# A change to a kernel

A Trainium2 kernel in raw Bass. Each change is traced through the code before it is run; then its result is given, and at the end why.

## The inputs

From the reference program:

~~~python
D_MODEL = 1024
BATCH = 1
SEQ = 256
DEPTH = 2
N_MIXERS = 2
N_HEADS = 16
HEAD_DIM = 64
NSA_KV_GROUPS = 4
NSA_Q_PER_GROUP = N_HEADS // NSA_KV_GROUPS
CMP_BLOCK = 32
CMP_STRIDE = 16
CMP_HIDDEN = 256
SEL_BLOCK = 64
SEL_TOPK = 16
SEL_Q_CHUNK = 64
WINDOW = 512
Q_BLOCK = 128
NUM_BUCKETS = 32
MAX_DISTANCE = 128
D_FF = 2816
RMS_EPS = 1e-6
NEG_INF = -1e30
FORCED_SCORE = 1e9
Q_DIM = N_HEADS * HEAD_DIM
KV_DIM = NSA_KV_GROUPS * HEAD_DIM
NSA_IN_DIM = Q_DIM + 6 * KV_DIM + 3 * N_HEADS
FOX_IN_DIM = 3 * Q_DIM + N_HEADS
N_NSA_LAYERS = (DEPTH + 1) // 2
N_FOX_LAYERS = DEPTH // 2
kernel_name = "nsa_fox_macaron_sandwich_hybrid"
_drawn_inputs = setup_inputs
def setup_inputs(seed: int = 0) -> dict:
    key = jax.random.key(seed)
    ks = jax.random.split(key, 16)
    nrm = lambda k, shape, fan_in: jax.random.normal(k, shape, jnp.float32) * (fan_in ** -0.5)
    dh = HEAD_DIM
    return {
        "x": jax.random.normal(ks[0], (BATCH, SEQ, D_MODEL), jnp.float32),
        "norm_g": 1.0 + 0.05 * jax.random.normal(ks[1], (DEPTH, 6, D_MODEL), jnp.float32),
        "ffn_w_gate": nrm(ks[2], (DEPTH, 2, D_MODEL, D_FF), D_MODEL),
        "ffn_w_up": nrm(ks[3], (DEPTH, 2, D_MODEL, D_FF), D_MODEL),
        "ffn_w_down": nrm(ks[4], (DEPTH, 2, D_FF, D_MODEL), D_FF),
        "rel_bias": 0.5 * jax.random.normal(ks[5], (NUM_BUCKETS, N_HEADS), jnp.float32),
        "nsa_w_in": nrm(ks[6], (N_NSA_LAYERS, D_MODEL, NSA_IN_DIM), D_MODEL),
        "nsa_cmp_pe": 0.1 * jax.random.normal(ks[7], (N_NSA_LAYERS, 2, CMP_BLOCK, dh), jnp.float32),
        "nsa_cmp_w1": nrm(ks[8], (N_NSA_LAYERS, 2, CMP_BLOCK * dh, CMP_HIDDEN), CMP_BLOCK * dh),
        "nsa_cmp_b1": 0.01 * jax.random.normal(ks[9], (N_NSA_LAYERS, 2, CMP_HIDDEN), jnp.float32),
        "nsa_cmp_w2": nrm(ks[10], (N_NSA_LAYERS, 2, CMP_HIDDEN, dh), CMP_HIDDEN),
        "nsa_w_out": nrm(ks[11], (N_NSA_LAYERS, Q_DIM, D_MODEL), Q_DIM),
        "fox_w_in": nrm(ks[12], (N_FOX_LAYERS, D_MODEL, FOX_IN_DIM), D_MODEL),
        "fox_b_f": 2.0 + 0.1 * jax.random.normal(ks[13], (N_FOX_LAYERS, N_HEADS), jnp.float32),
        "fox_w_out": nrm(ks[14], (N_FOX_LAYERS, Q_DIM, D_MODEL), Q_DIM),
    }
def setup_inputs(seed=0):
    import zlib
    import numpy as np
    out = dict(_drawn_inputs(seed))
    spreads = {}
    factors = {'nsa_cmp_b1': 6.62, 'fox_b_f': 30.544}
    for name, (base, spread) in spreads.items():
        noise = np.random.default_rng([zlib.crc32(name.encode()), seed]).standard_normal(out[name].shape)
        drawn = base * np.exp(spread * noise) if base else spread * noise
        out[name] = __import__('jax').numpy.asarray(drawn.astype(out[name].dtype))
    for name, factor in factors.items():
        out[name] = (out[name] * factor).astype(out[name].dtype)
    return out
~~~

## The kernel

This version passes the check below. Parts that the changes do not touch are left out, as marked.

~~~python
from contextlib import ExitStack
import numpy as np
import concourse.bass as bass
from concourse import mybir
F32 = mybir.dt.float32
F32R = mybir.dt.float32r
ALU = mybir.AluOpType
ACT = mybir.ActivationFunctionType
AX = mybir.AxisListType
P = 128
D = 1024
S = 256
KT = D // P
TT = S // P
FF = 2816
UC = 256
NCH = FF // UC
H = 16
DH = 64
G = 4
CB, CS = 32, 16
NC = (S - CB) // CS + 1
CP = 32
HID = 256
NB = 32
NEG = -1e30
EPS = 1e-6
RING = 3
IDLE_START, IDLE_BOUNDARY = 8, 7
LAG = 3
PB = LAG + 1
SCORES = S + P
KINDS = ["ffn", "nsa", "ffn", "ffn", "fox", "ffn"]
UNITS = {"ffn": 3 * NCH, "nsa": 14, "fox": 16}
U0 = [sum(UNITS[k] for k in KINDS[:s]) for s in range(len(KINDS))]
NUNITS = sum(UNITS[k] for k in KINDS)
NSUB = len(KINDS)
FFN_OF = {0: 0, 2: 1, 3: 2, 5: 3}
WHICH = [(0, 0), None, (0, 1), (1, 0), None, (1, 1)]
NORM = [(0, 0), (0, 2), (0, 4), (1, 0), (1, 2), (1, 4)]
C_ID, C_J, C_MASK, C_VALID, C_A1, C_A2, C_R, C_NEG, C_SEL = 0, 128, 256, 512, 514, 530, 546, 548, 564
C_END = 564 + P
GWC = 48 + 2 * H
def t5_bucket(rel):
    n = np.maximum(rel, 0)
    nf = np.maximum(n, 1).astype(np.float32)
    large = 16 + (np.log(nf / np.float32(16)) / np.float32(np.log(8.0)) * np.float32(16)).astype(np.int32)
    return np.where(n < 16, n, np.minimum(large, NB - 1))
# ... lines 49 to 64 left out
    def onehot(rel):
        o = np.zeros((NB + 1, len(rel)), np.float32)
        o[np.where(rel < 0, NB, t5_bucket(rel)), np.arange(len(rel))] = 1.0
        return o
    return c, onehot(S - 1 - np.arange(SCORES))
def trunk(nc, x, norm_g, w_gate, w_up, w_down, rel_bias, nsa_in, cmp_pe, cmp_w1, cmp_b1, cmp_w2,
          nsa_out, fox_in, fox_bf, fox_out, consts, onehots, out, scratch):
    with ExitStack() as ctx:
        def sb(name, shape, dt=F32):
            return ctx.enter_context(nc.sbuf_tensor(name, shape, dt))
        def sem(name):
            return ctx.enter_context(nc.semaphore(name))
        raw = sb("raw", [P, RING, 2048])
        whi = sb("whi", [P, RING, 2048], F32R)
        wlo = sb("wlo", [P, RING, 2048], F32R)
        res = sb("res", [P, TT, D])
        xhi = sb("xhi", [P, KT, S], F32R)
        xlo = sb("xlo", [P, KT, S], F32R)
        hhi = sb("hhi", [P, 2, S], F32R)
        hlo = sb("hlo", [P, 2, S], F32R)
        work = sb("work", [P, 4 * SCORES])
        silu_sb = work[:, 0:512]
        prod_sb = work[:, 512:1024]
        g_pre = sb("g_pre", [P, D])
        g_post = sb("g_post", [P, D])
        normed = sb("normed", [P, TT, D])
        prob = [v.rearrange("p (a n) -> p a n", a=2) for v in
                (work[:, 0:2 * SCORES], work[:, 2 * SCORES:4 * SCORES], normed[:, 0, 0:2 * SCORES], normed[:, 1, 0:2 * SCORES])]
        big = sb("big", [P, 4096])
        skew = big[:, :].rearrange("p (h n) -> p h n", h=H)
        w1 = big[:, :].rearrange("p (k n) -> p k n", k=16)
        kF = big[:, 0:2048].rearrange("p (k n) -> p k n", k=KT)
        vF = big[:, 2048:4096].rearrange("p (t n) -> p t n", t=TT)
        bias = sb("bias", [P, H, S])
        kcv = work[:, 0:1024].rearrange("p (r g t) -> p r g t", r=2, g=2)
        kN = sb("kN", [P, 2, 2, S])
# ... lines 101 to 125 left out
        smallT = sb("smallT", [P, 36])
        vrev = sb("vrev", [H, SCORES])
# ... lines 128 to 150 left out
        ps = ctx.enter_context(nc.psum_tensor("ps", [P, 8, 512], F32))
        ident = cst[:, C_ID:C_ID + P]
        YB, GB, UB, OB, MB = 0, 4, 5, 6, 7
        raw_in = [sem(f"raw_in{i}") for i in range(RING)]
        w_hi, w_lo, unit_done = sem("w_hi"), sem("w_lo"), sem("unit_done")
        res_in = [sem("res0_in"), sem("res1_in")]
        ident_in, first_hi = sem("ident_in"), sem("first_hi")
        second_hi = sem("second_hi")
        cst_in, gw_in, small_in = sem("cst_in"), sem("gw_in"), sem("small_in")
        tab_in, oh_in, w2_in, bf_in = sem("tab_in"), sem("oh_in"), sem("w2_in"), sem("bf_in")
        gpre_in, gpost_in = sem("gpre_in"), sem("gpost_in")
        half_set = sem("half_set")
        sumsq, mean_ready, rstd_ready = sem("sumsq"), sem("mean_ready"), sem("rstd_ready")
        y_ready, yg_ready, res_ready, normed_ready = (
            sem("y_ready"), sem("yg_ready"), sem("res_ready"), sem("normed_ready"))
        res_half, half_sumsq, half_mean = sem("res_half"), sem("half_sumsq"), sem("half_mean")
        xT_ready, xhi_ready, xlo_ready = sem("xT_ready"), sem("xhi_ready"), sem("xlo_ready")
        silu_ready, prod_ready, hhi_ready, hlo_ready = sem("silu_ready"), sem("prod_ready"), sem("hhi_ready"), sem("hlo_ready")
        prodT_mm = sem("prodT_mm")
        ghi_ready, glo_ready = sem("ghi_ready"), sem("glo_ready")
        pre_mm, pre_evac = sem("pre_mm"), sem("pre_evac")
        vrev_out, skew_in = sem("vrev_out"), sem("skew_in")
        bias_mm, bias_ready = sem("bias_mm"), sem("bias_ready")
        proj_ready = sem("proj_ready")
        w1_in = [sem("w1k_in"), sem("w1v_in")]
        pairs_in = [sem("pairsk_in"), sem("pairsv_in")]
        kx_in = sem("kx_in")
        gates_mm, gate_exp, gate_step, gate_ready, gateT_mm = sem("gates_mm"), sem("gate_exp"), sem("gate_step"), sem("gate_ready"), sem("gateT_mm")
        kcmp_zero = sem("kcmp_zero")
        flat_ready, hid_mm, hid_ready, hidR_zero, hidR_ready = sem("flat_ready"), sem("hid_mm"), sem("hid_ready"), sem("hidR_zero"), sem("hidR_ready")
        cmp_mm, cmp_ready = sem("cmp_mm"), sem("cmp_ready")
        sc_mm, sc_step, sc_logits, sc_exp = sem("sc_mm"), sem("sc_step"), sem("sc_logits"), sem("sc_exp")
# ... lines 183 to 193 left out
        STAGES = {"nsa": H, "fox": H // 2}
        def norm_index(s, post, t):
            if s == 0 and not post:
                return t
            if s == NSUB - 1 and post:
                return 4 * s + 2 + t
            return (4 * s + 2 + 2 * t) if post else (4 * s - 1 + 2 * t)
        def G_(u0, c):
            return u0 if isinstance(c, int) and c == 0 else u0 - 1 + 3 * c
        def wait_output(engine, s, t):
            if t == 0:
                engine.wait_ge(y_ready, s + 1)
            else:
                engine.wait_ge(unit_done, U0[s] + UNITS[KINDS[s]])
        block = ctx.enter_context(nc.Block())
        @block.sync
        def _(sp):
            def load(u, uses, view, src):
                if not (isinstance(u, int) and u < RING):
                    sp.wait_ge(w_lo, u - RING + 1)
                dst = raw[:, view[0], :].rearrange("p (a n) -> p a n", a=view[1])
                sp.dma_start(dst, src).then_inc(raw_in[view[0]], 16)
            def load_cols(u, slot, w, c0):
                load(u, None, (slot, KT), w[:, bass.ds(c0, UC)].rearrange("(k p) n -> p k n", p=P))
            def load_rows(u, slot, w, r0):
                load(u, None, (slot, 2), w[bass.ds(r0, UC), :].rearrange("(k p) n -> p k n", p=P))
            def load_small():
                sp.dma_start(cst[:, P:C_END], consts[:, P:C_END]).then_inc(cst_in, 16)
                sp.dma_start(pairs[0:NB + 1, 0:SCORES], onehots).then_inc(oh_in, 16)
                sp.dma_start(tab[0:NB, :], rel_bias).then_inc(tab_in, 16)
                sp.dma_start(tab[NB:NB + 1, :], consts[NB:NB + 1, C_NEG:C_NEG + H]).then_inc(tab_in, 16)
# ... lines 225 to 233 left out
            def load_x(t):
                sp.dma_start(res[:, t, :], x[0, t * P:(t + 1) * P, :]).then_inc(res_in[t], 16)
# ... lines 236 to 283 left out
            def between_sublayers(s):
                for t in range(TT):
                    rstd_of(s, 1, t)
                    if s + 1 < NSUB:
                        rstd_of(s + 1, 0, t)
            def load_gain(s, post):
                i, n = NORM[s]
                dst, signal = (g_post, gpost_in) if post else (g_pre, gpre_in)
                if s > 0:
                    pool.wait_ge(yg_ready if post else normed_ready, TT * s if post else 2 * TT * s)
                pool.dma_start(dst[:, :], bass.AP(norm_g.tensor, (i * 6 + n + post) * D, [[0, P], [1, D]])).then_inc(signal, 16)
            def scale_probs(n):
                b = n % PB
                pool.wait_ge(fac_ready, n + 1)
                for a in range(2):
                    for t, (c0, c1) in enumerate(((0, P), (P, SCORES))):
                        p_ = prob[b][:, a, c0:c1]
                        last = nc.gpsimd.tensor_scalar(p_, p_, fac[:, b, a, t:t + 1], 1.0, ALU.mult, ALU.mult)
                last.then_inc(prob_ready, 1)
# ... lines 303 to 318 left out
            def pair_tokens(kv):
                pool.wait_ge(proj_ready, kv + 3)
                if kv:
                    pool.wait_ge(flat_ready, 1)
                for a in range(2):
                    src = kcv[64 * a:64 * a + 64, kv, :, :]
                    pool.dma_start(pairsv[0:64, a:G:2, :], src).then_inc(pairs_in[kv], 16)
                    pool.dma_start(pairsv[64:128, a:G:2, 0:S - 1], src[:, :, 1:S]).then_inc(pairs_in[kv], 16)
# ... lines 327 to 356 left out
        def _(act):
            def hi(u, slot, uses):
                act.wait_ge(raw_in[slot], 16 * uses)
                if not (isinstance(u, int) and u < RING):
                    act.wait_ge(unit_done, u - RING + 1)
                nc.scalar.activation(whi[:, slot, :], raw[:, slot, :], ACT.Copy).then_inc(w_hi, 1)
            def hi_static(u):
                if u < NUNITS:
                    hi(u, u % RING, u // RING + 1)
            def square(s, post, t):
                i = norm_index(s, post, t)
                if post:
                    src = ps[:, YB + 2 * t:YB + 2 * t + 2, :]
                    wait_output(act, s, t)
                elif s == 0:
                    src = res[:, t, :].rearrange("p (a n) -> p a n", a=2)
                    act.wait_ge(res_in[t], 16)
                if i >= 1:
                    act.wait_ge(sumsq, i)
                if not post and s > 0:
                    j = TT * (s - 1) + t
                    act.wait_ge(res_half, j + 1)
                    nc.scalar.activation(ps[:, OB, :], res[:, t, 0:512], ACT.Square, accum_out=ss_half[:, j:j + 1]).then_inc(half_sumsq, 1)
                    act.wait_ge(res_ready, j + 1)
                    nc.scalar.activation(ps[:, MB, :], res[:, t, 512:1024], ACT.Square, accum_out=ss[:, i:i + 1]).then_inc(sumsq, 1)
                    return
                nc.scalar.activation(ps[:, OB:OB + 2, :], src, ACT.Square, accum_out=ss[:, i:i + 1]).then_inc(sumsq, 1)
            def split_x(s, t):
                for b in range(2):
                    i = 4 * s + 2 * t + b
                    act.wait_ge(xT_ready, i + 1)
                    src = ps[:, GB + 2 * t + b, :].rearrange("p (k n) -> p k n", k=4)
                    nc.scalar.activation(xhi[:, 4 * b:4 * b + 4, t * P:(t + 1) * P], src, ACT.Copy).then_inc(xhi_ready, 1)
            def silu(f, u0, c, first=False):
                act.wait_ge(unit_done, G_(u0, c) + 1)
                if not (isinstance(c, int) and c == 0 and f == 0):
                    act.wait_ge(prod_ready, NCH * f + c)
                nc.scalar.activation(silu_sb, ps[:, GB, :], ACT.Silu).then_inc(silu_ready, 1)
            def hidden_hi(f, c, dst=hhi):
                if isinstance(c, int) and c == 0:
                    act.wait_ge(prodT_mm, f + 1)
                    src = ps[:, MB, :]
                else:
                    act.wait_ge(prod_ready, NCH * f + c + 1)
                    src = prod_sb
                nc.scalar.activation(dst[:, 0:2, :], src.rearrange("p (a n) -> p a n", a=2), ACT.Copy).then_inc(hhi_ready, 1)
            def ffn(s):
                f, u0 = FFN_OF[s], U0[s]
                def chunk(c):
                    r = u0 // RING + c
                    dyn = not isinstance(c, int)
                    def split(k):
                        if dyn or u0 + 3 * c + k < NUNITS:
                            hi(u0 + k + 3 * c, (u0 + k) % RING, (u0 + k) // RING + 1 + c)
                    hidden_hi(f, c - 1)
                    split(1)
                    silu(f, u0, c)
                    split(2)
                    split(3)
                hi_static(u0 + 2)
                silu(f, u0, 0)
                hi_static(u0 + 3)
                chunk(1)
                if s == 0:
                    act.wait_ge(gw_in, 16 * 3)
                    nc.scalar.activation(ghi[:, :, :], gw, ACT.Copy).then_inc(ghi_ready, 1)
                    chunk(2)
                    chunk(3)
                    for k in range(8):
                        act.wait_ge(bias_mm, k + 1)
                        nc.scalar.activation(bias[:, 2 * k:2 * k + 2, :], ps[:, OB + k % 2, :].rearrange("p (a n) -> p a n", a=2),
                                             ACT.Copy).then_inc(bias_ready, 1)
                with act.Fori(4 if s == 0 else 2, NCH - 1) as c:
                    chunk(c)
                hidden_hi(f, NCH - 2)
                hi_static(u0 + 31)
                silu(f, u0, NCH - 1)
                hi_static(u0 + 32)
                hidden_hi(f, NCH - 1, xhi)
                hi_static(u0 + 33)
            def attend(kind, out_unit):
                n0, p0, N = STAGE0[kind], PAIR0[kind], STAGES[kind]
                per = 2 if kind == "nsa" else 1
                def exps(n):
                    b = n % PB
                    act.wait_ge(logits_ready, n + 1)
                    for a in range(2):
                        for t, (c0, c1) in enumerate(((0, P), (P, SCORES))):
                            p_ = prob[b][:, a, c0:c1]
                            last = nc.scalar.activation(p_, p_, ACT.Exp, bias=nmax[:, b, a, t:t + 1], scale=-1.0,
                                                        accum_out=ssum[:, b, a, t:t + 1])
                    last.then_inc(exp_done, 1)
                def heads_hi(k):
                    act.wait_ge(heads_mm, n0 + per * (k + 1))
                    nc.scalar.activation(xhi[:, k, :], ps[:, OB + k % 2, 0:S], ACT.Copy).then_inc(ohi_ready, 1)
                for i in range(N + LAG + 2):
                    if i >= LAG + 2 and (i - LAG - 1) % per == 0:
                        heads_hi((i - LAG - 1) // per - 1)
                    if i < N:
                        exps(n0 + i)
                    if i in (N, N + 2):
                        hi_static(out_unit + (i - N) // 2)
            act.dma_start(ident, consts[:, C_ID:C_ID + P]).then_inc(ident_in, 16)
            square(0, 0, 0)
            act.wait_ge(raw_in[0], 16)
            for cols, signal in ((slice(0, 1024), first_hi), (slice(1024, 2048), w_hi)):
                nc.scalar.activation(whi[:, 0, cols], raw[:, 0, cols], ACT.Copy).then_inc(signal, 1)
            split_x(0, 0)
            square(0, 0, 1)
            hi_static(1)
            split_x(0, 1)
            for s, kind in enumerate(KINDS):
# ... lines 469 to 471 left out
                else:
                    nproj = 10 if kind == "nsa" else 12
                    def evacuate(k):
                        act.wait_ge(unit_done, u0 + k + 1)
                        src = ps[:, GB + k % 2, :].rearrange("p (a n) -> p a n", a=2)
                        scale = 1.0
# ... lines 478 to 484 left out
                        else:
# ... lines 486 to 490 left out
                            return
                        nc.scalar.activation(dst, src, ACT.Copy, scale=scale).then_inc(proj_ready, 1)
                    hi_static(u0 + 2)
                    for k in range(1, nproj):
# ... lines 495 to 508 left out
                        if kind == "fox" and k == 3:
                            act.wait_ge(f_step, 2)
                            nc.scalar.activation(fT[:, 2, :], fT[:, 1, :], ACT.Exp, scale=-1.0).then_inc(f_exp, 1)
                            act.wait_ge(f_exp, 1)
                            nc.scalar.activation(fT[:, 3, :], fT[:, 2, :], ACT.Ln, bias=1.0).then_inc(f_ln, 1)
                    evacuate(nproj - 1)
                    if kind == "nsa":
                        act.wait_ge(sc_logits, 1)
                        nc.scalar.activation(sc[:, :, :, :], sc[:, :, :, :], ACT.Exp).then_inc(sc_exp, 1)
                    attend(kind, u0 + nproj + 2)
# ... lines 519 to 521 left out
                if s + 1 < NSUB:
                    u = U0[s + 1] + 1
                    act.wait_ge(raw_in[u % RING], 16 * (u // RING + 1))
                    act.wait_ge(unit_done, u - RING + 1)
                    nc.scalar.activation(whi[:, u % RING, 0:1024], raw[:, u % RING, 0:1024], ACT.Copy).then_inc(second_hi, 1)
                    square(s + 1, 0, 0)
                    nc.scalar.activation(whi[:, u % RING, 1024:2048], raw[:, u % RING, 1024:2048], ACT.Copy).then_inc(w_hi, 1)
                square(s, 1, 1)
                if s + 1 < NSUB:
# ... lines 531 to 534 left out
        def _(dve):
            def lo(u, slot):
                dve.wait_ge(w_hi, u + 1)
                nc.vector.tensor_tensor(wlo[:, slot, :], raw[:, slot, :], whi[:, slot, :].bitcast(F32), ALU.subtract).then_inc(w_lo, 1)
            def lo_static(u):
                if u < NUNITS:
                    lo(u, u % RING)
            def gain_output(s, t):
                if t == 0:
                    dve.wait_ge(gpost_in, 16 * (s + 1))
                wait_output(dve, s, t)
                dve.wait_ge(sumsq, norm_index(s, 1, t) + 1)
                nc.vector.tensor_tensor(normed[:, t, :].rearrange("p (a n) -> p a n", a=2), ps[:, YB + 2 * t:YB + 2 * t + 2, :],
                                        g_post[:, :].rearrange("p (a n) -> p a n", a=2), ALU.mult).then_inc(yg_ready, 1)
            def add_output(s, t):
                i = norm_index(s, 1, t)
                dve.wait_ge(yg_ready, TT * s + t + 1)
                dve.wait_ge(rstd_ready, i + 1)
                for cols, signal in ((slice(0, 512), res_half), (slice(512, 1024), res_ready)):
                    nc.vector.scalar_tensor_tensor(res[:, t, cols], normed[:, t, cols], rstd[:, i:i + 1], res[:, t, cols],
                                                   ALU.mult, ALU.add).then_inc(signal, 1)
            def norm_input(s, t):
                i = norm_index(s, 0, t)
                if t == 0:
                    dve.wait_ge(gpre_in, 16 * (s + 1))
                dve.wait_ge(res_in[t] if s == 0 else res_ready, 16 if s == 0 else TT * (s - 1) + t + 1)
                dve.wait_ge(rstd_ready, i + 1)
                for cols in (slice(0, 512), slice(512, 1024)):
                    nc.vector.scalar_tensor_tensor(normed[:, t, cols], res[:, t, cols], rstd[:, i:i + 1], g_pre[:, cols],
                                                   ALU.mult, ALU.mult).then_inc(normed_ready, 1)
            def split_x(s, t):
                for b in range(2):
                    dve.wait_ge(xhi_ready, 4 * s + 2 * t + b + 1)
                    src = ps[:, GB + 2 * t + b, :].rearrange("p (k n) -> p k n", k=4)
                    at = (slice(None), slice(4 * b, 4 * b + 4), slice(t * P, (t + 1) * P))
                    nc.vector.tensor_tensor(xlo[at], src, xhi[at].bitcast(F32), ALU.subtract).then_inc(xlo_ready, 1)
            def hidden(f, u0, c, hi_=hhi, lo_=hlo, done=None):
                dve.wait_ge(unit_done, done or u0 + 2 + 3 * c)
                dve.wait_ge(silu_ready, NCH * f + c + 1)
                if not (isinstance(c, int) and c == 0 and f == 0):
                    dve.wait_ge(hlo_ready, NCH * f + c)
                nc.vector.tensor_tensor(prod_sb, silu_sb, ps[:, UB, :], ALU.mult).then_inc(prod_ready, 1)
                dve.wait_ge(hhi_ready, NCH * f + c + 1)
                src = ps[:, MB, :] if isinstance(c, int) and c == 0 else prod_sb
                nc.vector.tensor_tensor(lo_[:, 0:2, :], src.rearrange("p (a n) -> p a n", a=2), hi_[:, 0:2, :].bitcast(F32),
                                        ALU.subtract).then_inc(hlo_ready, 1)
            def ffn(s):
                f, u0 = FFN_OF[s], U0[s]
                def chunk(c):
                    hidden(f, u0, c - 1)
                    for k in (1, 2, 3):
                        if not isinstance(c, int) or u0 + 3 * c + k < NUNITS:
                            lo(u0 + k + 3 * c, (u0 + k) % RING)
                lo_static(u0 + 2)
                lo_static(u0 + 3)
                chunk(1)
                if s == 0:
                    dve.wait_ge(ghi_ready, 1)
                    nc.vector.tensor_tensor(glo[:, :, :], gw, ghi[:, :, :].bitcast(F32), ALU.subtract).then_inc(glo_ready, 1)
                    dve.wait_ge(pre_mm, 1)
                    nc.vector.tensor_copy(smallT[:, :], ps[:, MB, 0:36])
                    nc.vector.tensor_copy(vrev[:, :], ps[0:H, MB, 64:64 + SCORES]).then_inc(pre_evac, 1)
                    chunk(2)
                    chunk(3)
                with dve.Fori(4 if s == 0 else 2, NCH - 1) as c:
                    chunk(c)
                hidden(f, u0, NCH - 2)
                for k in (31, 32):
                    lo_static(u0 + k)
                hidden(f, u0, NCH - 1, xhi, xlo, u0 + 31)
                lo_static(u0 + 33)
            def attend(kind, out_unit, after_logits):
                n0, p0, N = STAGE0[kind], PAIR0[kind], STAGES[kind]
                per = 2 if kind == "nsa" else 1
                mask = cst[:, C_MASK:C_MASK + S]
                def logits(n):
                    b = n % PB
                    dve.wait_ge(scores_mm, n + 1)
                    if n >= PB:
                        dve.wait_ge(probT_mm, n - PB + 1)
                    for a in range(2):
                        for t, (c0, c1) in enumerate(((0, P), (P, SCORES))):
                            j0 = P if t == 0 else 0
                            add = bias[:, n, j0:S] if kind == "nsa" else mask[:, j0:S]
                            last = nc.vector.tensor_tensor_reduce(
                                out=prob[b][:, a, c0:c1], in0=ps[:, 2 * (n % 2) + a, c0:c1], in1=add, scale=-1.0, scalar=3e38,
                                op0=ALU.add, op1=ALU.min, accum_out=nmax[:, b, a, t:t + 1])
                    last.then_inc(logits_ready, 1)
                def factors(n):
                    b = n % PB
                    dve.wait_ge(exp_done, n + 1)
                    if kind == "nsa":
                        nc.vector.reciprocal(rsum[:, b], ssum[:, b]).then_inc(rsum_ready, 1)
                        dve.wait_ge(rsum_ready, n + 1)
                        g_ = gate[:, :, 16 + n:48:16].rearrange("p t a -> p a t")
                        nc.vector.tensor_tensor(fac[:, b], rsum[:, b], g_, ALU.mult).then_inc(fac_ready, 1)
                    else:
                        nc.vector.reciprocal(fac[:, b], ssum[:, b]).then_inc(fac_ready, 1)
                def probs_T(n):
                    b = n % 2
                    dve.wait_ge(probT_mm, n + 1)
                    if n >= 2:
                        dve.wait_ge(heads_mm, n - 1)
                    nc.vector.tensor_copy(probT[:, b], ps[:, GB:GB + 2, 0:SCORES]).then_inc(probT_ready, 1)
                def heads_lo(k):
                    dve.wait_ge(ohi_ready, p0 + k + 1)
                    nc.vector.tensor_tensor(xlo[:, k, :], ps[:, OB + k % 2, 0:S], xhi[:, k, :].bitcast(F32),
                                            ALU.subtract).then_inc(olo_ready, 1)
                for i in range(N + LAG + 2):
                    if i < N:
                        logits(n0 + i)
                    if i in after_logits:
                        after_logits[i]()
                    if i == N:
                        factors(n0 + i - 1)
                        lo_static(out_unit)
                    if i == N + 3:
                        lo_static(out_unit + 1)
                    if LAG <= i < N + LAG:
                        probs_T(n0 + i - LAG)
                    if 1 <= i < N:
                        factors(n0 + i - 1)
                    if i >= LAG + 2 and (i - LAG - 1) % per == 0:
                        heads_lo((i - LAG - 1) // per - 1)
# ... lines 659 to 661 left out
            dve.wait_ge(w_hi, 1)
            nc.vector.tensor_tensor(wlo[:, 0, 1024:2048], raw[:, 0, 1024:2048], whi[:, 0, 1024:2048].bitcast(F32), ALU.subtract).then_inc(w_lo, 1)
            split_x(0, 0)
            norm_input(0, 1)
            lo_static(1)
            split_x(0, 1)
            for s, kind in enumerate(KINDS):
# ... lines 669 to 671 left out
                else:
# ... lines 673 to 751 left out
                        def spread(v):
                            return bass.AP(v[:, :, :].tensor, v[:, :, :].offset, [list(v[:, :, :].ap[0]), [1, TT * H], [0, NC]])
                        nc.vector.tensor_tensor(s3, s3, spread(cmx), ALU.subtract).then_inc(sc_logits, 1)
                    def compressed_probs():
                        dve.wait_ge(sc_exp, 1)
                        nc.vector.tensor_reduce(csum[:, :, :].rearrange("p t h -> p (t h)"), s3, AX.X, ALU.add).then_inc(sc_step, 1)
                        dve.wait_ge(sc_step, 3)
                        nc.vector.reciprocal(cfac[:, :, :], csum[:, :, :]).then_inc(sc_step, 1)
# ... lines 760 to 765 left out
                        dve.wait_ge(probc_zero, 1)
                        nc.vector.tensor_tensor(probc.rearrange("p t h c -> p (t h) c")[:, :, 0:NC], s3, spread(cfac), ALU.mult).then_inc(probc_ready, 1)
                    def compressed_transposed():
                        for t in range(TT):
                            dve.wait_ge(probcT_mm, t + 1)
                            nc.vector.tensor_copy(probcT[:, :, t * P:(t + 1) * P],
                                                  ps[:, MB - t, :].rearrange("p (g n) -> p g n", g=G)).then_inc(probcT_ready, 1)
                    attend(kind, u0 + nproj + 2, {0: compressed_probs, 2: compressed_transposed} if kind == "nsa" else {})
                    for k in range(2, 3):
# ... lines 775 to 778 left out
                if more:
# ... lines 780 to 787 left out
                    nc.vector.tensor_tensor(wlo[:, u % RING, 1024:2048], raw[:, u % RING, 1024:2048], whi[:, u % RING, 1024:2048].bitcast(F32),
                                            ALU.subtract).then_inc(w_lo, 1)
                if more:
                    norm_input(s + 1, 1)
# ... lines 792 to 796 left out
        def _(pe):
            def mm(out_, l, r, start, stop):
                return nc.tensor.matmul(out_, l, r, start=start, stop=stop)
            def split_mm(out_, l, r, start, stop):
                (lh, ll), (rh, rl) = l, r
                mm(out_, lh, rh, start, False)
                mm(out_, lh, rl, False, False)
                return mm(out_, ll, rh, False, stop)
            def wcols(slot):
                return [w[:, slot, :].rearrange("p (k n) -> p k n", k=KT) for w in (whi, wlo)]
            def wrows(slot):
                return [w[:, slot, :].rearrange("p (k n) -> p k n", k=2) for w in (whi, wlo)]
            def features(u, slot, bank, between=None):
                pe.wait_ge(w_lo, u + 1)
                wh, wl = wcols(slot)
                for a in range(2):
                    if a == 1 and between:
                        between()
                    for k in range(KT):
                        last = split_mm(ps[:, bank, a * S:(a + 1) * S], (wh[:, k, a * P:(a + 1) * P], wl[:, k, a * P:(a + 1) * P]),
                                        (xhi[:, k, :], xlo[:, k, :]), k == 0, k == KT - 1)
                last.then_inc(unit_done, 1)
            def tokens(u, slot, bank, tiles=(0, 1), x_parts=None, before={}):
                pe.wait_ge(w_lo, u + 1)
                wh, wl = wcols(slot)
                for t in tiles:
                    for k in range(KT):
                        if k in before:
                            before[k]()
                        if x_parts is not None and k in (0, 4):
                            pe.wait_ge(xlo_ready, x_parts + 1 + k // 4)
                        last = split_mm(ps[:, bank, t * UC:(t + 1) * UC], (xhi[:, k, t * P:(t + 1) * P], xlo[:, k, t * P:(t + 1) * P]),
                                        (wh[:, k, :], wl[:, k, :]), k == 0, k == KT - 1)
                if TT - 1 in tiles:
                    last.then_inc(unit_done, 1)
            def row_products(slot, left, k, t, first=False, final=False):
                wh, wl = wrows(slot)
                l = [v[:, t * P:(t + 1) * P] for v in left(k)]
                for b in range(2):
                    last = split_mm(ps[:, YB + 2 * t + b, :], l, (wh[:, k, 512 * b:512 * b + 512], wl[:, k, 512 * b:512 * b + 512]), first, final)
                return last
            def rows(u, slot, left, first):
                pe.wait_ge(w_lo, u + 1)
                for k in range(2):
                    for t in range(TT):
                        last = row_products(slot, left, k, t, first and k == 0)
                last.then_inc(unit_done, 1)
            def close_sublayer(u, lefts, inputs_ready):
                for t in range(TT):
                    for i in range(2):
                        if t == 0:
                            pe.wait_ge(w_lo, u + i + 1)
                            inputs_ready(i)
                        for k in range(2):
                            last = row_products((u + i) % RING, lefts[i], k, t, False, i == 1 and k == 1)
                        if t == 0:
                            if i == 1:
                                last.then_inc(y_ready, 1)
                        else:
                            last.then_inc(unit_done, 1)
            def transpose_input(s, t, halves=(0, 1)):
                for b in halves:
                    pe.wait_ge(normed_ready, 2 * (TT * s + t) + b + 1)
                    for k in range(4):
                        last = nc.tensor.transpose(ps[:, GB + 2 * t + b, k * P:(k + 1) * P], normed[:, t, (4 * b + k) * P:(4 * b + k + 1) * P], ident)
                    last.then_inc(xT_ready, 1)
            def hold_clock(n):
                for _ in range(n):
                    mm(ps[:, GB, 0:P], ident, ident, True, True)
            def open_sublayer(s):
                u0 = U0[s]
                hold_clock(IDLE_START if s == 0 else IDLE_BOUNDARY)
                transpose_input(s, 0)
                tokens(u0, u0 % RING, GB, (0,), 4 * s)
                tokens(u0 + 1, (u0 + 1) % RING, UB, (0,),
                       before={4: lambda: transpose_input(s, 1, (0,)), 6: lambda: transpose_input(s, 1, (1,))})
                tokens(u0, u0 % RING, GB, (1,), 4 * s + 2)
                tokens(u0 + 1, (u0 + 1) % RING, UB, (1,))
            def setup():
                pe.wait_ge(small_in, 32)
                pe.wait_ge(cst_in, 16)
                nc.tensor.transpose(ps[:, MB, 0:36], small[:, :], cst[0:36, C_ID:C_ID + 36])
                pe.wait_ge(tab_in, 32)
                pe.wait_ge(oh_in, 16)
                mm(ps[0:H, MB, 64:64 + SCORES], tab[:, :], back, True, True).then_inc(pre_mm, 1)
            def ffn(s):
                f, u0 = FFN_OF[s], U0[s]
                def first_T():
                    pe.wait_ge(prod_ready, NCH * f + 1)
                    for a in range(2):
                        for t in range(TT):
                            last = nc.tensor.transpose(ps[:, MB, a * S + t * P:a * S + (t + 1) * P],
                                                       prod_sb[:, t * UC + a * P:t * UC + (a + 1) * P], ident)
                    last.then_inc(prodT_mm, 1)
                def gate_(c, slot, first=False):
                    if not (isinstance(c, int) and c == 0):
                        pe.wait_ge(silu_ready, NCH * f + c)
                    features(G_(u0, c), slot, GB, first_T if first else None)
                def up_(c, slot):
                    if not (isinstance(c, int) and c == 0):
                        pe.wait_ge(prod_ready, NCH * f + c)
                    features(u0 + 1 + 3 * c, slot, UB)
                def down_(c, slot, first=False):
                    pe.wait_ge(hlo_ready, NCH * f + c + 1)
                    rows(u0 + 3 + 3 * c, slot, lambda k: (hhi[:, k, :], hlo[:, k, :]), first)
                def chunk(c, first=False):
                    gate_(c, (u0 + 2) % RING, first)
                    down_(c - 1, u0 % RING, first)
                    up_(c, (u0 + 1) % RING)
                chunk(1, True)
                if s == 0:
                    setup()
                    chunk(2)
                    chunk(3)
                    pe.wait_ge(skew_in, 16)
                    for k in range(8):
                        if k >= 2:
                            pe.wait_ge(bias_ready, k - 1)
                        mm(ps[:, OB + k % 2, :], cst[:, C_J:C_J + P], skew[:, 2 * k:2 * k + 2, :], True, True).then_inc(bias_mm, 1)
                with pe.Fori(4 if s == 0 else 2, NCH - 1) as c:
                    chunk(c)
                gate_(NCH - 1, (u0 + 29) % RING)
                pe.wait_ge(prod_ready, NCH * f + NCH - 1)
                features(u0 + 30, (u0 + 30) % RING, UB)
                close_sublayer(u0 + 31, (lambda k: (hhi[:, k, :], hlo[:, k, :]), lambda k: (xhi[:, k, :], xlo[:, k, :])),
                               lambda i: pe.wait_ge(hlo_ready, NCH * f + NCH - 1 + i))
            def gates(bank, c0, c1):
                pe.wait_ge(glo_ready, 1)
                for k in range(KT):
                    last = split_mm(ps[0:c1 - c0, bank, 0:S], (ghi[:, k, c0:c1], glo[:, k, c0:c1]), (xhi[:, k, :], xlo[:, k, :]),
                                    k == 0, k == KT - 1)
                last.then_inc(gates_mm, 1)
            def compress_hidden(kv):
                pe.wait_ge(flat_ready, kv + 1)
                pe.wait_ge(w1_in[kv], 16)
                if kv:
# ... lines 933 to 954 left out
                def side(h):
                    return slice(64 * (h % 2), 64 * (h % 2) + 64)
                def keys(n, a):
                    if kind == "nsa":
                        h, g = n, n // G
                        k_ = kN if h % 2 == g % 2 else kX
                        return h, k_[side(h), a, g // 2, :]
                    h = 2 * (n - n0) + a
                    return h, kFs[a][:, h // 2, :]
                def values(n, a, t):
                    if kind == "nsa":
                        return vN[:, a, t, (n // G) * DH:(n // G + 1) * DH]
                    h = 2 * (n - n0) + a
                    return vF[:, t, h * DH:(h + 1) * DH]
# ... lines 969 to 1065 left out
                    def compressed_T():
                        pe.wait_ge(probc_ready, 1)
                        pe.wait_ge(cmp_ready, 2)
                        for t in range(TT):
                            for g in range(G):
                                last = nc.tensor.transpose(ps[:, MB - t, g * P:(g + 1) * P],
                                                           probc[:, t, G * g:G * g + G, :].rearrange("p h c -> p (h c)"), ident)
                            last.then_inc(probcT_mm, 1)
# ... lines 1074 to 1076 left out
                def heads_of(k):
                    return lambda j: (xhi[:, 2 * k + j, :], xlo[:, 2 * k + j, :])
                def out_rows(k):
                    pe.wait_ge(olo_ready, PAIR0[kind] + 2 * k + 2)
                    rows(u0 + nproj + k, (u0 + nproj + k) % RING, heads_of(k), k == 0)
# ... lines 1082 to 1084 left out
_INS = ["x", "norm_g", "ffn_w_gate", "ffn_w_up", "ffn_w_down", "rel_bias", "nsa_w_in", "nsa_cmp_pe",
        "nsa_cmp_w1", "nsa_cmp_b1", "nsa_cmp_w2", "nsa_w_out", "fox_w_in", "fox_b_f", "fox_w_out"]
def kernel(**inputs):
# ... lines 1088 to 1092 left out
    for name, a in [(n, inputs[n]) for n in _INS] + [("consts", consts), ("onehots", onehots)]:
        a = np.ascontiguousarray(a)
        arrays[f"in_{name}"] = a
        args.append(nc.dram_tensor(f"in_{name}", a.shape, mybir.dt.from_np(a.dtype), kind="ExternalInput").ap())
    args.append(nc.dram_tensor("out_0", (1, S, D), F32, kind="ExternalOutput").ap())
    args.append(nc.dram_tensor("scratch", (H, SCORES), F32, kind="Internal").ap())
# ... lines 1099 to 1102 left out
~~~

## The check

Each version is built for the chip and then run in the instruction-level simulator with its race detector on. The run must end, and the outputs must be finite and agree with the reference within bounds. A version can fail by a data race, a semaphore race, a deadlock, NaN or inf, wrong values, a read of memory that it has not written, or a refusal by the build. The simulator fills memory that was never written with NaN and refuses most reads of bytes that still belong to an earlier tile.

## Change 1, to the kernel above

~~~diff
--- before.py
+++ after.py
@@ -78,13 +78,14 @@
         whi = sb("whi", [P, RING, 2048], F32R)
         wlo = sb("wlo", [P, RING, 2048], F32R)
         res = sb("res", [P, TT, D])
-        xhi = sb("xhi", [P, KT, S], F32R)
-        xlo = sb("xlo", [P, KT, S], F32R)
+        xhl = sb("xhl", [P, KT, 2, S], F32R)
+        xhi, xlo = xhl[:, :, 0, :], xhl[:, :, 1, :]
         hhi = sb("hhi", [P, 2, S], F32R)
         hlo = sb("hlo", [P, 2, S], F32R)
         work = sb("work", [P, 4 * SCORES])
         silu_sb = work[:, 0:512]
         prod_sb = work[:, 512:1024]
+        up_sb = work[:, 1024:1536]
         g_pre = sb("g_pre", [P, D])
         g_post = sb("g_post", [P, D])
         normed = sb("normed", [P, TT, D])
@@ -167,6 +168,7 @@
         xT_ready, xhi_ready, xlo_ready = sem("xT_ready"), sem("xhi_ready"), sem("xlo_ready")
         silu_ready, prod_ready, hhi_ready, hlo_ready = sem("silu_ready"), sem("prod_ready"), sem("hhi_ready"), sem("hlo_ready")
         prodT_mm = sem("prodT_mm")
+        gate_cross, up_cross, gate_sum, up_sum = sem("gate_cross"), sem("up_cross"), sem("gate_sum"), sem("up_sum")
         ghi_ready, glo_ready = sem("ghi_ready"), sem("glo_ready")
         pre_mm, pre_evac = sem("pre_mm"), sem("pre_evac")
         vrev_out, skew_in = sem("vrev_out"), sem("skew_in")
@@ -387,11 +389,25 @@
                     act.wait_ge(xT_ready, i + 1)
                     src = ps[:, GB + 2 * t + b, :].rearrange("p (k n) -> p k n", k=4)
                     nc.scalar.activation(xhi[:, 4 * b:4 * b + 4, t * P:(t + 1) * P], src, ACT.Copy).then_inc(xhi_ready, 1)
-            def silu(f, u0, c, first=False):
+            def cross_of(bank):
+                return ps[:, bank:bank + 2, S:2 * S]
+            def gate_cross_out(f, u0, c):
                 act.wait_ge(unit_done, G_(u0, c) + 1)
-                if not (isinstance(c, int) and c == 0 and f == 0):
-                    act.wait_ge(prod_ready, NCH * f + c)
-                nc.scalar.activation(silu_sb, ps[:, GB, :], ACT.Silu).then_inc(silu_ready, 1)
+                act.wait_ge(prod_ready, NCH * f + c)
+                nc.scalar.activation(silu_sb.rearrange("p (a n) -> p a n", a=2), cross_of(GB), ACT.Copy).then_inc(gate_cross, 1)
+            def up_cross_out(f, u0, c, done=None):
+                act.wait_ge(unit_done, done or u0 + 2 + 3 * c)
+                nc.scalar.activation(up_sb.rearrange("p (a n) -> p a n", a=2), cross_of(OB), ACT.Copy).then_inc(up_cross, 1)
+            def silu(f, u0, c):
+                if isinstance(c, int) and c == 0:
+                    act.wait_ge(unit_done, u0 + 1)
+                    if f > 0:
+                        act.wait_ge(prod_ready, NCH * f)
+                    src = ps[:, GB, :]
+                else:
+                    act.wait_ge(gate_sum, (NCH - 1) * f + c)
+                    src = silu_sb
+                nc.scalar.activation(silu_sb, src, ACT.Silu).then_inc(silu_ready, 1)
             def hidden_hi(f, c, dst=hhi):
                 if isinstance(c, int) and c == 0:
                     act.wait_ge(prodT_mm, f + 1)
@@ -408,10 +424,16 @@
                     def split(k):
                         if dyn or u0 + 3 * c + k < NUNITS:
                             hi(u0 + k + 3 * c, (u0 + k) % RING, (u0 + k) // RING + 1 + c)
-                    hidden_hi(f, c - 1)
-                    split(1)
+                    if dyn or c > 1:
+                        up_cross_out(f, u0, c - 1)
+                        split(1)
+                        hidden_hi(f, c - 1)
+                    else:
+                        hidden_hi(f, c - 1)
+                        split(1)
+                    gate_cross_out(f, u0, c)
+                    split(2)
                     silu(f, u0, c)
-                    split(2)
                     split(3)
                 hi_static(u0 + 2)
                 silu(f, u0, 0)
@@ -428,10 +450,13 @@
                                              ACT.Copy).then_inc(bias_ready, 1)
                 with act.Fori(4 if s == 0 else 2, NCH - 1) as c:
                     chunk(c)
+                up_cross_out(f, u0, NCH - 2)
+                hi_static(u0 + 31)
                 hidden_hi(f, NCH - 2)
-                hi_static(u0 + 31)
+                gate_cross_out(f, u0, NCH - 1)
+                hi_static(u0 + 32)
                 silu(f, u0, NCH - 1)
-                hi_static(u0 + 32)
+                up_cross_out(f, u0, NCH - 1, u0 + 31)
                 hidden_hi(f, NCH - 1, xhi)
                 hi_static(u0 + 33)
             def attend(kind, out_unit):
@@ -568,21 +593,40 @@
                     src = ps[:, GB + 2 * t + b, :].rearrange("p (k n) -> p k n", k=4)
                     at = (slice(None), slice(4 * b, 4 * b + 4), slice(t * P, (t + 1) * P))
                     nc.vector.tensor_tensor(xlo[at], src, xhi[at].bitcast(F32), ALU.subtract).then_inc(xlo_ready, 1)
-            def hidden(f, u0, c, hi_=hhi, lo_=hlo, done=None):
-                dve.wait_ge(unit_done, done or u0 + 2 + 3 * c)
-                dve.wait_ge(silu_ready, NCH * f + c + 1)
-                if not (isinstance(c, int) and c == 0 and f == 0):
+            def main_of(bank):
+                return ps[:, bank:bank + 2, 0:S]
+            def gate_add(f, c):
+                dve.wait_ge(gate_cross, (NCH - 1) * f + c)
+                v = silu_sb.rearrange("p (a n) -> p a n", a=2)
+                nc.vector.tensor_tensor(v, v, main_of(GB), ALU.add).then_inc(gate_sum, 1)
+            def hidden(f, u0, c, hi_=hhi, lo_=hlo):
+                if isinstance(c, int) and c == 0:
+                    dve.wait_ge(unit_done, u0 + 2)
+                    dve.wait_ge(silu_ready, NCH * f + 1)
+                    if f > 0:
+                        dve.wait_ge(hlo_ready, NCH * f)
+                    nc.vector.tensor_tensor(prod_sb, silu_sb, ps[:, UB, :], ALU.mult).then_inc(prod_ready, 1)
+                else:
+                    dve.wait_ge(up_cross, (NCH - 1) * f + c)
+                    v = up_sb.rearrange("p (a n) -> p a n", a=2)
+                    nc.vector.tensor_tensor(v, v, main_of(OB), ALU.add).then_inc(up_sum, 1)
+                    dve.wait_ge(up_sum, (NCH - 1) * f + c)
+                    dve.wait_ge(silu_ready, NCH * f + c + 1)
                     dve.wait_ge(hlo_ready, NCH * f + c)
-                nc.vector.tensor_tensor(prod_sb, silu_sb, ps[:, UB, :], ALU.mult).then_inc(prod_ready, 1)
+                    nc.vector.tensor_tensor(prod_sb, silu_sb, up_sb, ALU.mult).then_inc(prod_ready, 1)
                 dve.wait_ge(hhi_ready, NCH * f + c + 1)
                 src = ps[:, MB, :] if isinstance(c, int) and c == 0 else prod_sb
                 nc.vector.tensor_tensor(lo_[:, 0:2, :], src.rearrange("p (a n) -> p a n", a=2), hi_[:, 0:2, :].bitcast(F32),
                                         ALU.subtract).then_inc(hlo_ready, 1)
             def ffn(s):
                 f, u0 = FFN_OF[s], U0[s]
-                def chunk(c):
+                def chunk(c, after_hidden=None):
                     hidden(f, u0, c - 1)
+                    if after_hidden:
+                        after_hidden()
                     for k in (1, 2, 3):
+                        if k == 2:
+                            gate_add(f, c)
                         if not isinstance(c, int) or u0 + 3 * c + k < NUNITS:
                             lo(u0 + k + 3 * c, (u0 + k) % RING)
                 lo_static(u0 + 2)
@@ -591,17 +635,19 @@
                 if s == 0:
                     dve.wait_ge(ghi_ready, 1)
                     nc.vector.tensor_tensor(glo[:, :, :], gw, ghi[:, :, :].bitcast(F32), ALU.subtract).then_inc(glo_ready, 1)
-                    dve.wait_ge(pre_mm, 1)
-                    nc.vector.tensor_copy(smallT[:, :], ps[:, MB, 0:36])
-                    nc.vector.tensor_copy(vrev[:, :], ps[0:H, MB, 64:64 + SCORES]).then_inc(pre_evac, 1)
-                    chunk(2)
+                    def setup_out():
+                        dve.wait_ge(pre_mm, 1)
+                        nc.vector.tensor_copy(smallT[:, :], ps[:, MB, 0:36])
+                        nc.vector.tensor_copy(vrev[:, :], ps[0:H, MB, 64:64 + SCORES]).then_inc(pre_evac, 1)
+                    chunk(2, setup_out)
                     chunk(3)
                 with dve.Fori(4 if s == 0 else 2, NCH - 1) as c:
                     chunk(c)
                 hidden(f, u0, NCH - 2)
-                for k in (31, 32):
-                    lo_static(u0 + k)
-                hidden(f, u0, NCH - 1, xhi, xlo, u0 + 31)
+                lo_static(u0 + 31)
+                gate_add(f, NCH - 1)
+                lo_static(u0 + 32)
+                hidden(f, u0, NCH - 1, xhi, xlo)
                 lo_static(u0 + 33)
             def attend(kind, out_unit, after_logits):
                 n0, p0, N = STAGE0[kind], PAIR0[kind], STAGES[kind]
@@ -816,6 +862,17 @@
                         last = split_mm(ps[:, bank, a * S:(a + 1) * S], (wh[:, k, a * P:(a + 1) * P], wl[:, k, a * P:(a + 1) * P]),
                                         (xhi[:, k, :], xlo[:, k, :]), k == 0, k == KT - 1)
                 last.then_inc(unit_done, 1)
+            def twin_features(u, slot, bank, between=None):
+                pe.wait_ge(w_lo, u + 1)
+                wh, wl = wcols(slot)
+                for a in range(2):
+                    if a == 1 and between:
+                        between()
+                    for k in range(KT):
+                        cols = slice(a * P, (a + 1) * P)
+                        mm(ps[:, bank + a, 0:2 * S], wh[:, k, cols], xhl[:, k, :, :].rearrange("p b n -> p (b n)"), k == 0, False)
+                        last = mm(ps[:, bank + a, 0:S], wl[:, k, cols], xhi[:, k, :], False, k == KT - 1)
+                last.then_inc(unit_done, 1)
             def tokens(u, slot, bank, tiles=(0, 1), x_parts=None, before={}):
                 pe.wait_ge(w_lo, u + 1)
                 wh, wl = wcols(slot)
@@ -889,35 +946,44 @@
                                                        prod_sb[:, t * UC + a * P:t * UC + (a + 1) * P], ident)
                     last.then_inc(prodT_mm, 1)
                 def gate_(c, slot, first=False):
-                    if not (isinstance(c, int) and c == 0):
-                        pe.wait_ge(silu_ready, NCH * f + c)
-                    features(G_(u0, c), slot, GB, first_T if first else None)
-                def up_(c, slot):
-                    if not (isinstance(c, int) and c == 0):
-                        pe.wait_ge(prod_ready, NCH * f + c)
-                    features(u0 + 1 + 3 * c, slot, UB)
+                    if first:
+                        pe.wait_ge(silu_ready, NCH * f + 1)
+                    else:
+                        pe.wait_ge(gate_sum, (NCH - 1) * f + c - 1)
+                    twin_features(G_(u0, c), slot, GB, first_T if first else None)
+                def up_(c, slot, first=False, u=None):
+                    if not first:
+                        pe.wait_ge(up_sum, (NCH - 1) * f + c - 1)
+                    twin_features(u or u0 + 1 + 3 * c, slot, OB)
                 def down_(c, slot, first=False):
                     pe.wait_ge(hlo_ready, NCH * f + c + 1)
                     rows(u0 + 3 + 3 * c, slot, lambda k: (hhi[:, k, :], hlo[:, k, :]), first)
                 def chunk(c, first=False):
                     gate_(c, (u0 + 2) % RING, first)
                     down_(c - 1, u0 % RING, first)
-                    up_(c, (u0 + 1) % RING)
+                    up_(c, (u0 + 1) % RING, first)
                 chunk(1, True)
                 if s == 0:
+                    gate_(2, (u0 + 2) % RING)
+                    pe.wait_ge(up_sum, 1)
                     setup()
-                    chunk(2)
-                    chunk(3)
+                    down_(1, u0 % RING)
+                    pe.wait_ge(pre_evac, 1)
+                    up_(2, (u0 + 1) % RING)
+                    gate_(3, (u0 + 2) % RING)
+                    down_(2, u0 % RING)
+                    pe.wait_ge(up_sum, 2)
                     pe.wait_ge(skew_in, 16)
                     for k in range(8):
                         if k >= 2:
                             pe.wait_ge(bias_ready, k - 1)
                         mm(ps[:, OB + k % 2, :], cst[:, C_J:C_J + P], skew[:, 2 * k:2 * k + 2, :], True, True).then_inc(bias_mm, 1)
+                    pe.wait_ge(bias_ready, 8)
+                    up_(3, (u0 + 1) % RING)
                 with pe.Fori(4 if s == 0 else 2, NCH - 1) as c:
                     chunk(c)
                 gate_(NCH - 1, (u0 + 29) % RING)
-                pe.wait_ge(prod_ready, NCH * f + NCH - 1)
-                features(u0 + 30, (u0 + 30) % RING, UB)
+                up_(NCH - 1, (u0 + 30) % RING, False, u0 + 30)
                 close_sublayer(u0 + 31, (lambda k: (hhi[:, k, :], hlo[:, k, :]), lambda k: (xhi[:, k, :], xlo[:, k, :])),
                                lambda i: pe.wait_ge(hlo_ready, NCH * f + NCH - 1 + i))
             def gates(bank, c0, c1):
~~~

### Trace

1. Hunks in order.
   - Buffers: `xhi`, `xlo` become views of `xhl [P, KT, 2, S]`; `up_sb = work[:, 1024:1536]` is new.
   - Semaphores: `gate_cross`, `up_cross`, `gate_sum`, `up_sum`.
   - ACT: `gate_cross_out` reads columns 256:512 of banks 4,5 into `silu_sb`; `up_cross_out` reads those of banks 6,7 into `up_sb`; `silu` works in place for c>0; the chunk and tail are reordered.
   - DVE: `gate_add` and a new `hidden` add columns 0:256; `setup_out` moves after `hidden(1)`.
   - PE: `twin_features` writes banks GB+a or OB+a; setup and bias work is interleaved with chunks 2 and 3.

2. Storage. Two `[8,256]` fp32 tensors became one `[8,2,256]`, so no growth. `work` has 4*384 = 1536 columns, so `up_sb` ends exactly at its end. In the printed aliases only `prob[1]` (768:1536) overlaps it. Some alias lines are left out, so an unseen user of those columns is not judged.

3. Are the views legal operands? `xhl[:, k, :, :]` has steps 256 and 1, so `(b n)` merges to 512 contiguous columns. 512 is the moving limit and 512 fp32 fill exactly one bank. `xhi[:, k, :]` is contiguous, and dim 0 is still the partition. `hidden_hi(..., xhi)` writes `[P,2,256]` with step 512 between k, an ordinary free-dim step. The DVE adds take one SBUF and one PSUM input, within the Trainium skill's PSUM rule that a VectorE instruction takes at most one PSUM tensor.

4. Arithmetic in `twin_features`. At k=0 the first matmul starts over 0:512, giving wh·xhi in 0:256 and wh·xlo in 256:512. The next, with `start=False`, adds wl·xhi to 0:256. For k=1..7 both accumulate. Main plus cross equals the three products of `split_mm`. Does it matter that columns 256:512 never see `stop=True`? The Trainium skill's PSUM page says `last_mm` has no observable effect on hardware, and that hardware allows a synchronised partial read, so on the chip it does not matter. The two halves a=0 and a=1 occupy different banks, so neither start clears the other's bits.

5. First trip, bank 5. Chunk 0's up result is in UB=5, and `gate_(1)` will write 4 and 5. Bank 4: it waits `silu_ready >= NCH*f+1`, so silu(0) has finished reading. Bank 5 is written at a=1, after `first_T`, which waits `prod_ready >= NCH*f+1`; prod(0) has read UB. `first_T` puts its transposes in bank 7. `up_(1, first)` writes 6 and 7 with no `up_sum` wait; could it overwrite the transposes? `down_(0)` precedes it on PE and waits `hlo_ready >= NCH*f+1`. That lo subtract followed `hhi_ready`, so both readers of MB are done. Earlier contents of banks 6,7, the transposed input of tile 1, were consumed before `xlo_ready`, which `tokens` waited for.

6. Counts, f=0, u0=0. Gate c is unit 3c-1, down c-1 is 3c, up c is 3c+1. `gate_cross_out` waits unit_done 3c, and `up_cross_out` waits 3c+2: correct. For c=10 up is unit 31 by that formula, but the code passes `u0+30`. Recheck: 1+3*10 = 31, whereas the gate formula gives 29, and in the loop `down_(c-1)` with `u0+3+3*(c-1)` is 3c. So up(9)=28, gate(10)=29, then up(10)=30 by explicit argument because down(9) is deferred to `close_sublayer` unit 31. ACT passes `done=u0+31`. These agree.

7. Each new semaphore rises once per c=1..10. `up_cross_out` runs for c=1..8 from chunks 2..9, then for 9 and 10 in the tail: ten. `gate_cross_out` runs for chunks 1..9 and the tail: ten. `gate_sum` and `up_sum` likewise. Bases `(NCH-1)*f` are therefore exact; for f=3, c=10 the threshold is 40. Each semaphore has one incrementing engine.

8. Middle trip, c=5, f=0. ACT: `up_cross_out(4)` waits unit_done 14; hi(16) needs unit_done 14; `hidden_hi(4)` needs prod 5; `gate_cross_out(5)` needs unit_done 15 and prod 5; hi(17) needs 15; silu(5) needs gate_sum 5; hi(18) needs 16. DVE: up add 4, prod 4, lo part, lo(16), `gate_add(5)`, lo(17), lo(18). PE: gate(5) needs w_lo 15, supplied in chunk 4, and gate_sum 4; down(4) needs hlo 5; up(5) needs w_lo 17 and up_sum 4. Of PE's units, hi(18) waits only for down(4), which waits for nothing later than `hidden(4)`. No cycle appears.

9. Reuse of SBUF. Can `up_cross_out(c)` overwrite `up_sb` while prod(c-1) reads it? ACT ran `gate_cross_out(c)` earlier, with `prod_ready >= NCH*f+c`, which means prod(c-1) completed. In the tail, `gate_cross_out(10)` covers prod(9). `silu_sb` passes ACT, DVE, ACT through `gate_cross` and `gate_sum`, and prod waits both `up_sum` and `silu_ready`; the same-engine read after the in-place add is thus covered by an explicit `up_sum` wait. `prod_sb` is guarded by `hlo_ready`.

10. Reuse of PSUM. `gate_(c)` waits `gate_sum` c-1; that add waited `gate_cross`, so both ACT and DVE reads are finished. `up_` waits `up_sum` c-1 the same way. ACT and DVE never read a bank simultaneously, since DVE waits for the ACT read of the pair. At the close, `y_ready` needs hlo 11, after up add 10; the squares into 6,7 and the next transposes into 4..7 follow it.

11. Setup at s=0. PE: gate(2), `up_sum >= 1`, `setup()` into bank 7, down(1), `pre_evac >= 1`, up(2). DVE's `hidden(1)` raises `up_sum` before it reaches `setup_out`, so `pre_mm` can arrive. down(1) needs hlo 2, also from `hidden(1)`, before the evacuation. w_lo stands at 7 when `setup_out` waits, as before the change, so SP load progress is not reduced.

12. Bias work. After gate(3), down(2) and `up_sum >= 2`, banks 6,7 are free. ACT reaches its bias copies only after `chunk(3)`, whose last item hi(12) needs unit_done 10, that is down(2), already ahead of the bias matmuls. DVE finishes lo(12) too, without up(3), so w_lo reaches 13 before `skew_in` is needed, again the old level. `bias_ready >= 8` protects up(3). ACT's next `up_cross_out(3)` comes after all eight copies.

13. End of sublayer and `prob` aliasing. `hidden_hi(10, xhi)` follows unit_done u0+31, so PE has finished reading `xhi` as the input. `prob[1]` writes by DVE come after DVE's own `up_sb` reads and later cross-engine waits; before a following FFN, attention's readers finish ahead of the PE units that ACT waits for. Left-out parts of attention and tables do not alter the printed FFN chain.

14. Weighing. The riskiest new access is the first `up_(1)` write to bank 7, closed by `pe.wait_ge(hlo_ready, NCH * f + c + 1)` in `down_`. Next is the setup reuse of banks 6,7, closed by `up_sum`, `pre_evac` and `bias_ready` waits. No fault follows from the printed lines; the forecast is a pass, with residual doubt over left-out aliases of `work`.

Verdict before the run: it passes the check (chance of passing: 88 in 100).

### Result

The version passed the check. It also gave the right result on a Trainium2 chip.

## Why change 1 passed

A near version deadlocked:

~~~text
DeadlockException: Deadlock detected!
simulate(): machine quiescent with 9 timeline(s) still parked — deadlock:
  Core 0: DVE waits for PE, PE waits for DVE.
  The program has branches, so an instruction said to be still to come may never run.
  Core 0: DVE is stuck at I-1579 (TensorCopy, kernel.py:637): pre_mm (Sem145) is 0 and must be >= 1. PE I-2780 (Matmult, kernel.py:842) would add 1, but comes 3 instructions after I-2776, where PE is stuck.
[cut]
~~~

From that version to this one:

~~~diff
--- before.py
+++ after.py
@@ -621,6 +621,8 @@
             def ffn(s):
                 f, u0 = FFN_OF[s], U0[s]
-                def chunk(c):
+                def chunk(c, after_hidden=None):
                     hidden(f, u0, c - 1)
+                    if after_hidden:
+                        after_hidden()
                     for k in (1, 2, 3):
                         if k == 2:
@@ -634,8 +636,9 @@
                     dve.wait_ge(ghi_ready, 1)
                     nc.vector.tensor_tensor(glo[:, :, :], gw, ghi[:, :, :].bitcast(F32), ALU.subtract).then_inc(glo_ready, 1)
-                    dve.wait_ge(pre_mm, 1)
-                    nc.vector.tensor_copy(smallT[:, :], ps[:, MB, 0:36])
-                    nc.vector.tensor_copy(vrev[:, :], ps[0:H, MB, 64:64 + SCORES]).then_inc(pre_evac, 1)
-                    chunk(2)
+                    def setup_out():
+                        dve.wait_ge(pre_mm, 1)
+                        nc.vector.tensor_copy(smallT[:, :], ps[:, MB, 0:36])
+                        nc.vector.tensor_copy(vrev[:, :], ps[0:H, MB, 64:64 + SCORES]).then_inc(pre_evac, 1)
+                    chunk(2, setup_out)
                     chunk(3)
                 with dve.Fori(4 if s == 0 else 2, NCH - 1) as c:
@@ -962,7 +965,7 @@
                 chunk(1, True)
                 if s == 0:
+                    gate_(2, (u0 + 2) % RING)
                     pe.wait_ge(up_sum, 1)
                     setup()
-                    gate_(2, (u0 + 2) % RING)
                     down_(1, u0 % RING)
                     pe.wait_ge(pre_evac, 1)
~~~

The easiest place to break is the bias set-up at s=0, because `setup()` writes bank 7 (MB), which now also holds half of the up result from `up_(1, first)`. PE must therefore hold `pe.wait_ge(up_sum, 1)` before `setup()`. That increment comes from the DVE add in `hidden(f, u0, 1)`, the first call of `chunk(2, setup_out)`.

`chunk(2, setup_out)` calls `hidden` before `after_hidden()`, so `up_sum` rises before DVE stops at `dve.wait_ge(pre_mm, 1)`. `hidden(1)` itself needs only `up_(1)`, the ACT copies and `silu(1)`, none of which waits for `setup()`.

In the near version the `pre_mm` wait stood in front of `chunk(2)`. DVE stopped at the TensorCopy I-1579 with `pre_mm` 0. PE stopped at I-2776, before the Matmult I-2780 that would add 1; the printed part of the message does not name PE's semaphore, but it says that PE waits for DVE, and `pe.wait_ge(up_sum, 1)` is the only wait on DVE between the matmuls of `up_(1)` and that Matmult. The rule is from the code: an in-order queue must not wait for a result whose producer waits for a later instruction of that same queue.

The third hunk moves `gate_(2)` ahead of the wait. Alone it leaves the cycle standing; the first two alone would likely remove it (not run).

The trace in hindsight. Step 11 decided it: "DVE's `hidden(1)` raises `up_sum` before it reaches `setup_out`, so `pre_mm` can arrive" is exactly the order the near version lacked. 

Recounts agree: up(10) is unit 30, each new semaphore ends at ten per FFN (40 at f=3), `w_lo` stands at 7 at `setup_out`, and hi(12) needs unit_done 10, given by down(2).

Step 14 ranked the first `up_(1)` write above the setup reuse; the near version broke in the latter, which the trace had also closed. Steps 2 and 13 leaned on left-out lines for other users of `work`; the pass settles that doubt for these inputs in the simulator, and the right chip result agrees.

To carry over. When a PSUM bank gains a new user and a wait is added before its old set-up write, check that the engine raising that semaphore does so ahead of its own wait for the set-up's result.
